# A change to a kernel

A Trainium2 kernel in raw Bass. Each change is traced through the code before it is run; then its result is given, and at the end why.

## The inputs

From the reference program:

~~~python
D_MODEL = 2048
BATCH = 1
SEQ = 256
DEPTH = 1
DEC_BATCH = 8
DEC_SEQ = 4
PAST_LEN = 1024
PAGE_SIZE = 128
HEAD_DIM = 128
N_MIX_HEADS = D_MODEL // HEAD_DIM
MEM_HEADS = 4
FOX_HEADS = (N_MIX_HEADS - MEM_HEADS) // 2
HGRN_HEADS = N_MIX_HEADS - MEM_HEADS - FOX_HEADS
FOX_W = FOX_HEADS * HEAD_DIM
HGRN_W = HGRN_HEADS * HEAD_DIM
MEM_W = MEM_HEADS * HEAD_DIM
MIX_W = FOX_W + HGRN_W + MEM_W
IN_W = 3 * FOX_W + FOX_HEADS + 4 * HGRN_W + MEM_W
MEM_TOKENS = 256
Q_BLOCK = 128
HGRN_CHUNK = 64
N_GROUPS = 4
EXPERTS_PER_GROUP = 8
N_EXPERTS = N_GROUPS * EXPERTS_PER_GROUP
EXPERT_FF = D_MODEL // 4
TOP_K = 2
MOE_BLOCK = 128
EPS = 1e-6
FOX_FORGET_BIAS = 2.0
kernel_name = 'hymba_fox_hgrn2_hier_moe_step'
~~~

The reference program's inputs, by name, type and shape:

~~~text
x_prompt: float32 [1, 256, 2048]
x_sample: float32 [8, 4, 2048]
cache_fox_k: float32 [1, 80, 128, 6, 128]
cache_fox_v: float32 [1, 80, 128, 6, 128]
cache_fox_logf: float32 [1, 80, 128, 6]
cache_mem_k: float32 [1, 8, 256, 4, 128]
cache_mem_v: float32 [1, 8, 256, 4, 128]
state_hgrn: float32 [1, 8, 6, 128, 128]
page_table: int32 [8, 8]
mem_prompt: float32 [1, 256, 2048]
g_attn_norm: float32 [1, 2048]
w_in: float32 [1, 2048, 5894]
b_fox_f: float32 [1, 6]
g_fox_q: float32 [1, 128]
g_fox_k: float32 [1, 128]
lb_logits: float32 [2, 768]
g_hgrn_out: float32 [1, 128]
g_mem_norm: float32 [1, 2048]
w_mem_kv: float32 [1, 2048, 1024]
g_mem_q: float32 [1, 128]
g_mem_k: float32 [1, 128]
w_out: float32 [1, 2048, 2048]
g_ffn_norm: float32 [1, 2048]
w_router_group: float32 [1, 2048, 4]
b_router_group: float32 [1, 4]
w_router_expert: float32 [1, 2048, 32]
b_router_expert: float32 [1, 32]
w_gate_e: float32 [1, 32, 2048, 512]
w_up_e: float32 [1, 32, 2048, 512]
w_down_e: float32 [1, 32, 512, 2048]
~~~

## The kernel

This version passes the check below. Parts that the changes do not touch are left out, as marked.

~~~python
from contextlib import ExitStack
import concourse.bass as bass
from concourse import mybir
D = 2048
P = 128
KC = D // P
SEQ = 256
NB, NL = 8, 4
NS = NB * NL
T = SEQ + NS
TILES = [(0, P), (P, P), (SEQ, NS)]
MEM = 256
HF, HG, HM = 6, 6, 4
FW, MW = HF * P, HM * P
IN_W = 7 * FW + HF + MW
FF_COL = 3 * FW
NPG, PG = 8, 128
POOL = 80
PAST = NPG * PG
KEYS = PAST + NS
CH = 16
NCH = SEQ // CH
NE, NG, EPG = 32, 4, 8
FFW = 512
FB = FFW // P
EPS = 1e-6
SCALE = float(P) ** -0.5
NEG = -1.0e30
HQ, HFG, HI, HGT, FQ, FK, FV, MQ = 0, 6, 12, 18, 24, 30, 36, 42
NBLK = 46
NN = HF + HF + HM + HM + HG
SLOTS = 64
PAIRS = NE // 2
UNITS_PAIR = 12
UPP = 11
def build(nc, x_prompt, x_sample, cache_fox_k, cache_fox_v, cache_fox_logf, cache_mem_k, cache_mem_v,
# ... lines 37 to 42 left out
    ALU, ACT, AX = mybir.AluOpType, mybir.ActivationFunctionType, mybir.AxisListType
    ds = bass.ds
# ... lines 45 to 59 left out
    with ctx:
        ctx.enter_context(nc.allow_non_contiguous_dma(reason="small vectors and column blocks"))
        def sb(name, shape, dt=f32):
            return ctx.enter_context(nc.sbuf_tensor(name, shape, dt))
        def sem(name):
            return ctx.enter_context(nc.semaphore(name))
        ident = sb("ident", [P, P])
# ... lines 67 to 69 left out
        causal = sb("causal", [P, P])
        sel48 = sb("sel48", [NB * HF, NB, HF, NL])
        causal4 = sb("causal4", [NL, NB, NS])
        rep4 = sb("rep4", [NL, HF, NL])
        batch_of = sb("batch_of", [NS, NB])
        chunk_of = sb("chunk_of", [P, P // CH])
        rows = sb("rows", [65, P])
# ... lines 77 to 84 left out
        G_ATT, G_MEM, G_FFN = cols[:, 0:KC], cols[:, KC:2 * KC], cols[:, 2 * KC:3 * KC]
# ... lines 86 to 89 left out
        def view(off, *dims):
            n = 1
            for d in dims:
                n *= d
            a = arena[:, off:off + n]
            if len(dims) == 2:
                return a.rearrange("p (a b) -> p a b", b=dims[1])
            if len(dims) == 3:
                return a.rearrange("p (a b c) -> p a b c", b=dims[1], c=dims[2])
            return a
        RAW = 0
        CAT = RAW + NBLK * T
        MRAW = CAT + KC * T
        MTOK = MRAW + 8 * MEM
        TOK = MTOK + 2 * 1024
        WORK = TOK + 9 * FW
        raw = view(RAW, NBLK, T)
# ... lines 107 to 109 left out
        cat = view(CAT, KC, T)
# ... lines 111 to 113 left out
        ktok, vtok = (view(TOK + n * 3 * FW, 3, FW) for n in range(2))
# ... lines 115 to 117 left out
        WEND = WORK + KC * T + 2 * KC * 384 + KC * HF
        def heads2(n):
            return view(TOK + n * 2 * T, 2, T)
# ... lines 121 to 135 left out
        vpages = view(WORK + 4 * FW, NPG, FW)
        keysT = view(WORK + 12 * FW, HF, PAST)
        dprob = view(WORK + 12 * FW + HF * PAST, KEYS)
        mk_in = view(MRAW, 2, MW)
        mv_in = view(MRAW + 2 * MW, 2, MW)
        mkeysT = view(MRAW + 4 * MW, HM, MEM)
        mprob = view(MRAW + 4 * MW + HM * MEM, MEM)
        dprobT = view(MRAW + 4 * MW + HM * MEM + MEM, 248)
        dpT = dprobT[:, 0:192].rearrange("p (g r) -> p g r", r=24)
        mpT = dprobT[:, 192:224].rearrange("p (g r) -> p g r", r=16)
        npT = dprobT[0:NS, 224:248]
        wo_slot = [view(o, KC, 256) for o in (RAW, WORK, WORK + 4096)]
        attnT = view(WORK + 9216, 2, T)
        h_tok = view(TOK, 3, D)
        UNIT = 4096
        LATE, LATE_END = 5 * UNIT, TOK
        HSC = TOK + 3 * D
        YT = HSC + 3 * D
        UNIT5 = YT + KC * T
        FREE = UNIT5 + UNIT
        unit = [view(o, UNIT) for o in (UNIT, 2 * UNIT, UNIT5, 0, 3 * UNIT, 4 * UNIT)]
        YB = (0, 1, 6, 7)
# ... lines 158 to 169 left out
        def late(*dims):
            nonlocal LATE
            n = 1
            for d in dims:
                n *= d
            LATE += n
            assert LATE <= LATE_END
            return view(LATE - n, *dims)
# ... lines 178 to 197 left out
        HTF = [(t, c, 4) for t in range(2) for c in range(0, KC, 4)] + [(2, 0, KC)]
        HT_FILLS = len(HTF)
        def ht_out(f):
            t, c, m = HTF[f]
            return PS[:, 4 * (f % 2), :].rearrange("p (c t) -> p c t", c=m)[:, :, 0:TILES[t][1]]
        q_rows = sb("q_rows", [P, HF * 28])
        mq_rows = sb("mq_rows", [P, HM * 20])
        sel_b = sb("sel_b", [NB * HF, HF * NL])
        causal_b = view(WORK + 12 * FW + HF * PAST + KEYS, NS)[0:NL]
        nmax = sb("nmax", [P, 4])
        psum_p = sb("psum_p", [P, 4])
# ... lines 209 to 219 left out
        decay = sb("decay", [NB * HF, KEYS])
# ... lines 221 to 223 left out
        PS = ctx.enter_context(nc.psum_tensor("PS", [P, 8, 512], f32))
# ... lines 225 to 347 left out
        v_loaded = sem("v_loaded")
# ... lines 349 to 351 left out
        q_clear = sem("q_clear")
        q_set = sem("q_set")
        d_scored = sem("d_scored")
        d_max = sem("d_max")
        d_exp = sem("d_exp")
        d_rcp = sem("d_rcp")
        d_prob = sem("d_prob")
        d_t = sem("d_t")
        d_tc = sem("d_tc")
        d_pv = sem("d_pv")
        d_out = sem("d_out")
        dve_step = sem("dve_step")
        NORM = [(mem_tok_in[:, 0], P, 3), (mem_tok_in[:, 1], P, 4),
                (x_tok[:, 0], P, 0), (x_tok[:, 1], P, 1), (x_tok[:, 2], NS, 2)]
        FILLS = [(n, c, 4) for n in range(4) for c in range(0, KC, 4)] + [(4, 0, KC)]
        def fill_out(f, w):
            n, c, m = FILLS[f]
            return PS[:, f % 8, :].rearrange("p (c t) -> p c t", c=m)[:, :, 0:w]
        NORMS = [(raw[:, FQ + h, :], T, 0) for h in range(HF)] + [(raw[:, FK + h, :], T, 1) for h in range(HF)] + \
# ... lines 371 to 373 left out
        TOKF = []
# ... lines 375 to 383 left out
        NTF = len(TOKF)
        UNITS = [(True, h, qb) for h in range(HF) for qb in range(2)] + \
                [(False, h, qb) for h in range(HM) for qb in range(2)]
        NU = len(UNITS)
        def width(u):
            fox, h, qb = UNITS[u]
            return (qb + 1) * P if fox else MEM
        ORDER = [3, 4, 5, 0, 1, 2]
        LAST = [FV + h for h in range(HF)] + [MQ + h for h in range(HM)]
        block = ctx.enter_context(nc.Block())
        @block.sync
        def _(sp):
# ... lines 396 to 432 left out
            sp.dma_start(fox_logf_p[0, 0].rearrange("(a t) h -> t a h", t=P), lftok[:, 0:2, :]).then_inc(out_done, 16)
            sp.dma_start(fox_logf_s[0].rearrange("b l h -> (b l) h"), lftok[0:NS, 2, :]).then_inc(out_done, 16)
            no += 2
            sp.dma_start(ptab_row[:, :], page_table.rearrange("(a b) g -> a (b g)", a=1)).then_inc(ptrow_in, 16)
            sp.wait_ge(ptrow_in, 16)
            def load_key_page(b, g, first=False):
                page = sp.value_load(ptab_row[0:1, ds(b * NPG + g, 1)], min_val=0, max_val=POOL - 1)
                if not first:
                    sp.wait_ge(kt_filled, b * 9 + (g - 8))
                sp.dma_start(kpage[g], k_pages[ds(page, 1)].rearrange("g t n -> t (g n)")).then_inc(k_in[g], 16)
            def load_mem_keys(b, first=False):
                if not first:
                    sp.wait_ge(kt_filled, b * 9)
                sp.dma_start(mk_in, cache_mem_k[0][ds(b, 1)].rearrange("b (a t) h d -> t (b a) (h d)", t=P)).then_inc(mk_loaded, 16)
            for g in (0, 1, 2, 5, 6, 7):
                load_key_page(0, g, True)
# ... lines 449 to 456 left out
            sp.wait_ge(hn_done, NN)
            sp.dma_start(wo_slot[0], w_out_d[:, :, 0:256]).then_inc(wo_in[0], 16)
            sp.wait_ge(d_pv, NB)
            for n in (1, 2):
                sp.dma_start(wo_slot[n], w_out_d[:, :, n * 256:(n + 1) * 256]).then_inc(wo_in[n], 16)
            sp.wait_ge(out_done, 16 * no)
            for t, (t0, n) in enumerate(TILES):
# ... lines 464 to 471 left out
            def load_unit(p, u, slot):
                x, half, which = u % 2, (u // 2) % 2, u // 4
                k = (KC, KC, FB)[which] // 2
                src = (w_gate_d, w_up_d, w_down_d)[which][ds(p * 2 + x, 1), :, half * k:(half + 1) * k, :]
                sp.dma_start(unit[slot].rearrange("p (k n) -> p k n", k=k), src.rearrange("e p k n -> p (e k) n")).then_inc(unit_in[slot], 16)
            def ring_loads(p):
                for u in range(UNITS_PAIR):
                    if u < 5:
                        sp.wait_ge(units_used, p * UPP - (4 - u))
                    elif u == 5:
                        sp.wait_ge(yst_filled, p * 4)
                    else:
                        sp.wait_ge(units_used, p * UPP + (u - 5))
                    load_unit(p, u, u % 6)
# ... lines 486 to 528 left out
        def _(pool):
            n_set = 0
            def fill(ap, v):
                nonlocal n_set
                pool.memset(ap, v).then_inc(consts_set, 1)
                n_set += 1
            def pick(ap, op, value, base, pattern, cm):
                nonlocal n_set
                pool.wait_ge(consts_set, n_set)
                pool.affine_select(out=ap, in_=ap, compare_op=op, fill=value, base=base, pattern=pattern,
                                   channel_multiplier=cm).then_inc(consts_set, 1)
                n_set += 1
# ... lines 541 to 557 left out
            pick(sel48[:, :, :, :], ALU.not_equal, 1.0, 0, [[-HF, NB], [-1, HF], [0, NL]], 1)
            pick(causal4[:, :, :], ALU.is_ge, NEG, 0, [[-NL, NB], [1, NS]], 0)
            pick(causal4[:, :, :], ALU.is_ge, NEG, 0, [[NL, NB], [-1, NS]], 1)
            pick(rep4[:, :, :], ALU.not_equal, 1.0, 0, [[0, HF], [-1, NL]], 1)
            pick(batch_of[:, :], ALU.is_ge, 0.0, 0, [[-NL, NB]], 1)
            pick(batch_of[:, :], ALU.is_ge, 0.0, NL - 1, [[NL, NB]], -1)
            pick(chunk_of[:, :], ALU.is_ge, 0.0, 0, [[-CH, P // CH]], 1)
# ... lines 565 to 574 left out
            def states_out(h):
                pool.wait_ge(ds_used, 10 * h + 8)
                pool.dma_start(hgrn_state_p[0, 0, h], states[:, NCH - 1, :]).then_inc(stp_out, 16)
                pool.wait_ge(ds_used, 10 * h + 10)
                pool.dma_start(hgrn_state_s[0, :, h].rearrange("b k v -> k b v"), s_in[h % 2]).then_inc(sts_out[h % 2], 16)
                if h + 2 < HG:
                    pool.wait_ge(sts_out[h % 2], 16 * (h // 2 + 1))
                    pool.dma_start(s_in[h % 2], state_hgrn[0, :, h + 2].rearrange("b k v -> k b v")).then_inc(s_loaded[h % 2], 16)
# ... lines 583 to 598 left out
            def load_values(b, first=False):
                for g in range(NPG):
                    page = pool.value_load(ptab_row[0:1, ds(b * NPG + g, 1)], min_val=0, max_val=POOL - 1)
                    if not first:
                        pool.wait_ge(d_pv, b)
                    pool.dma_start(vpages[:, g, :], v_pages[ds(page, 1)].rearrange("g t n -> t (g n)")).then_inc(v_loaded, 16)
                if first:
                    pool.wait_ge(pa_out, NU)
                else:
                    pool.wait_ge(d_pv, b)
                pool.dma_start(mv_in, cache_mem_v[0][ds(b, 1)].rearrange("b (a t) h d -> t (b a) (h d)", t=P)).then_inc(v_loaded, 16)
# ... lines 610 to 613 left out
        def _(act):
# ... lines 615 to 647 left out
            def block_out(n):
                act.wait_ge(blk_filled, 44 + n + 1)
                act.activation(raw[:, LAST[n], :], PS[:, n % 4, 0:T], ACT.Copy).then_inc(blk_drained, 1)
# ... lines 651 to 694 left out
            for n, (dst, m, srcs) in enumerate(TOKF):
                act.wait_ge(tk_filled, n + 1)
                act.activation(dst, PS[0:m, 2 + n % 2, 0:len(srcs) * P], ACT.Copy).then_inc(tk_drained, 1)
            act.wait_ge(c_filled, 1)
            act.activation(negc[:, :], PS[0:HF, 5, 0:SEQ], ACT.Copy, scale=-1.0).then_inc(negc_set, 1)
            act.wait_ge(dec_filled, 1)
            act.activation(decay[:, :], PS[0:NB * HF, 0:3, :].rearrange("p a b -> p (a b)")[:, 0:KEYS], ACT.Copy).then_inc(decay_set, 1)
            for s in range(NU + 2):
                if s < NU:
# ... lines 704 to 706 left out
                    act.activation(probs[:, s % 2, 0:width(s)], PS[:, s % 2, 0:width(s)], ACT.Exp, bias=nmax[:, s % 2:s % 2 + 1],
                                   accum_out=psum_p[:, s % 2:s % 2 + 1]).then_inc(pa_exp, 1)
                if s >= 2:
                    fox, h, qb = UNITS[s - 2]
                    act.wait_ge(pa_pv, s - 1)
                    act.activation(cat[:, h if fox else 12 + h, qb * P:(qb + 1) * P], PS[:, 4 + s % 2, 0:P], ACT.Copy).then_inc(pa_out, 1)
            def keys_out(b, u, first=False):
                for g in range(9):
                    bank = 2 * ((u + g) % 2)
                    if g == 0 and not first:
                        act.wait_ge(d_scored, b)
                    act.wait_ge(kt_filled, b * 9 + (g + 1))
                    src = PS[:, bank, :].rearrange("p (h t) -> p h t", t=P)
                    if g < NPG:
                        act.activation(keysT[:, 0:4, g * P:(g + 1) * P], src, ACT.Copy).then_inc(kt_act, 1)
                    else:
                        act.activation(mkeysT[:, 0:2, :], PS[:, bank, :].rearrange("p (h t) -> p h t", t=MEM), ACT.Copy).then_inc(kt_act, 1)
            def decode_exp(b, first=False):
                act.wait_ge(d_max, b + 1)
                if not first:
                    act.wait_ge(d_t, b)
                act.activation(dprob[0:24, :], PS[0:24, 4:7, :].rearrange("p a b -> p (a b)")[:, 0:KEYS], ACT.Exp, bias=nmax[0:24, 2:3],
                               accum_out=psum_p[0:24, 2:3])
                act.activation(mprob[0:16, :], PS[0:16, 6, 64:64 + MEM], ACT.Exp, bias=nmax[0:16, 3:4],
                               accum_out=psum_p[0:16, 3:4]).then_inc(d_exp, 1)
            def decode_out(b):
                act.wait_ge(d_pv, b + 1)
                act.activation(cat[:, 0:HF, ds(b * NL + SEQ, NL)], PS[:, 7, 256:280].rearrange("p (h q) -> p h q", q=NL), ACT.Copy)
                act.activation(cat[:, 12:16, ds(b * NL + SEQ, NL)], PS[:, 7, 280:296].rearrange("p (h q) -> p h q", q=NL), ACT.Copy).then_inc(d_out, 1)
            keys_out(0, 0, True)
            decode_exp(0, True)
            keys_out(1, 1)
            decode_out(0)
            with act.Fori(0, 3) as i:
                for u in range(2):
                    decode_exp(i * 2 + (u + 1))
                    keys_out(i * 2 + (u + 2), u)
                    decode_out(i * 2 + (u + 1))
            decode_exp(NB - 1)
            decode_out(NB - 1)
            for n in range(KC):
                act.wait_ge(wo_filled, n + 1)
                if n >= 2:
                    act.wait_ge(at_filled, n - 1)
                act.activation(attnT[:, n % 2, :], PS[:, n % 2, 0:T], ACT.Copy).then_inc(wo_drained, 1)
            act.wait_ge(h_added, 3 * KC)
            for t, (t0, n) in enumerate(TILES):
                if t:
                    act.wait_ge(h_ssq, t)
                act.activation(h_scaled[0:n, t, :], h_tok[0:n, t, :], ACT.Square, accum_out=ssq[0:n, 5 + t:6 + t]).then_inc(h_ssq, 1)
            act.wait_ge(h_ssq, 3)
            for t, (t0, n) in enumerate(TILES):
                act.activation(rstd[0:n, 5 + t:6 + t], ssq[0:n, 5 + t:6 + t], ACT.Sqrt, bias=eps_t[0:n, :], scale=1.0 / D).then_inc(h_sqrt, 1)
            for n, (o, i) in enumerate(((rw[:, :, 0:NG], rw[:, :, 0:NG]), (rw[:, :, 60:61], rw[:, :, 60:61]))):
                act.wait_ge(rt_sub, n + 1)
                act.activation(o, i, ACT.Exp).then_inc(rt_exp, 1)
            def pair_act(p):
                act.wait_ge(units_used, p * UPP + 4)
                act.activation(hS[:, :], PS[:, 0, :], ACT.Silu).then_inc(pair_silu, 1)
                act.wait_ge(ph_filled, p + 1)
                act.activation(hT.rearrange("p k s -> p (k s)"), PS[:, 6, :], ACT.Copy).then_inc(pair_hT, 1)
                act.wait_ge(g_filled, p + 1)
                act.activation(gate_slot[:, :], PS[:, 7, 0:T], ACT.Copy).then_inc(g_copied, 1)
                for n in (0, 2):
                    act.wait_ge(yst_filled, p * 4 + (n + 1))
                    act.activation(yslot[:, n * 512:(n + 1) * 512], PS[:, YB[n], :], ACT.Copy).then_inc(yst_act, 1)
            act.wait_ge(h_out, 48)
            with act.Fori(0, PAIRS) as p:
# ... lines 775 to 786 left out
        def _(dve):
            steps = [0]
            def step(ins):
                steps[0] += 1
                ins.then_inc(dve_step, 1)
                dve.wait_ge(dve_step, steps[0])
# ... lines 793 to 804 left out
            def drain(f):
                n, c, m = FILLS[f]
                w = NORM[n][1]
                dst, g = (memT, G_MEM) if n < 2 else (xT, G_ATT)
                t0 = (n if n < 2 else n - 2) * P
                dve.wait_ge(tT_filled, f + 1)
                dve.tensor_tensor(dst[:, c:c + m, t0:t0 + w], fill_out(f, w),
                                  g[:, c:c + m].rearrange("p (c a) -> p c a", a=1).to_broadcast([P, m, w]),
                                  ALU.mult).then_inc(tT_drained, 1)
# ... lines 814 to 839 left out
            def pr(a):
                return a[:, :, 0:SEQ].rearrange("p h (n t) -> p h n t", t=CH)
            def sa(a):
                return a[:, :, SEQ:T].rearrange("p h (n t) -> p h n t", t=NL)
            def packed(buf, j):
                return buf.rearrange("p h t -> p (h t)")[:, 0:2 * NCH * (CH - j)].rearrange("p (h n t) -> p h n t", h=2, n=NCH)
            S_OFF = [0, 64, 112, 144]
            def spacked(a, j):
                return a[:, S_OFF[j]:S_OFF[j] + 16 * (NL - j)].rearrange("p (h n t) -> p h n t", h=2, n=NB)
            with dve.Fori(0, 3) as g:
                n_step = 0
                def gstep(ins):
                    nonlocal n_step
                    n_step += 1
                    ins.then_inc(hg_step, 1)
                    dve.wait_ge(hg_step, g * G_STEPS + n_step)
# ... lines 856 to 863 left out
                def add_distance(j):
                    dve.wait_ge(intra_filled, g * 17 + (j + 1))
                    o = gO if j == 0 else gTmp
                    dve.tensor_tensor(pr(o)[:, :, :, j:CH], packed(PS[:, 6 + j % 2, :].rearrange("p (h t) -> p h t", h=2), j),
                                      pr(gV)[:, :, :, 0:CH - j], ALU.mult).then_inc(intra_used, 1)
                    dve.wait_ge(intra_used, g * 17 + (j + 2))
                    if j:
                        gstep(dve.tensor_tensor(pr(gO)[:, :, :, j:CH], pr(gO)[:, :, :, j:CH], pr(gTmp)[:, :, :, j:CH], ALU.add))
# ... lines 872 to 915 left out
            def ststep(ins):
                nonlocal n_st
                n_st += 1
                ins.then_inc(st_step, 1)
                dve.wait_ge(st_step, n_st)
            def add_inter(h):
                dve.wait_ge(oi_filled, h + 1)
                o = cat[:, 6 + h, CH:T]
                dve.tensor_tensor(o, o, PS[:, 7, CH:T], ALU.add).then_inc(o_added, 1)
# ... lines 925 to 969 left out
            step(dve.tensor_copy(lftok[:, 0:2, :], PS[:, 4, 0:2 * HF].rearrange("p (t h) -> p t h", h=HF)))
            dve.tensor_copy(lftok[0:NS, 2, :], PS[0:NS, 4, 2 * HF:3 * HF]).then_inc(lft_drained, 1)
            dve.wait_ge(lft_drained, 1)
            dve.tensor_tensor(lfm[:, :, :], lftok[0:NS, 2:3, :].to_broadcast([NS, NB, HF]),
                              batch_of[:, :].rearrange("p (b a) -> p b a", a=1).to_broadcast([NS, NB, HF]),
                              ALU.mult).then_inc(lfm_done, 1)
            for s in range(NU + 2):
# ... lines 977 to 989 left out
                if s < NU:
                    dve.wait_ge(pa_scored, s + 1)
                    if s >= 2:
                        dve.wait_ge(pa_exp, s - 1)
                    dve.tensor_reduce(nmax[:, s % 2:s % 2 + 1], PS[:, s % 2, 0:width(s)], AX.X, ALU.max, negate=True).then_inc(pa_max, 1)
            dve.memset(q_rows[:, :], 0.0).then_inc(q_clear, 1)
            dve.memset(mq_rows[:, :], 0.0).then_inc(q_clear, 1)
            dve.wait_ge(q_clear, 2)
            def queries(b, first=False):
                if not first:
                    dve.wait_ge(d_scored, b)
                q = ds(b * NL + SEQ, NL)
                dve.tensor_copy(q_rows[:, :].rearrange("p (h c) -> p h c", c=28)[:, :, 0:NL], raw[:, FQ:FQ + HF, q])
                dve.tensor_copy(mq_rows[:, :].rearrange("p (h c) -> p h c", c=20)[:, :, 0:NL], raw[:, MQ:MQ + HM, q])
                dve.tensor_copy(causal_b.rearrange("p (a k) -> p a k", a=1), causal4[:, ds(b, 1), :])
                dve.tensor_copy(sel_b[:, :].rearrange("p (a h q) -> p a h q", a=1, q=NL), sel48[:, ds(b, 1), :, :]).then_inc(q_set, 1)
            def keys_out(b, u, gs):
                for g in gs:
                    bank = 2 * ((u + g) % 2) + 1
                    dve.wait_ge(kt_filled, b * 9 + (g + 1))
                    if g < NPG:
                        dve.tensor_copy(keysT[:, 4:6, g * P:(g + 1) * P],
                                        PS[:, bank, 0:2 * P].rearrange("p (h t) -> p h t", t=P)).then_inc(kt_dve, 1)
                    else:
                        dve.tensor_copy(mkeysT[:, 2:4, :], PS[:, bank, :].rearrange("p (h t) -> p h t", t=MEM)).then_inc(kt_dve, 1)
            def decode_max(b):
                dve.wait_ge(d_scored, b + 1)
                dve.tensor_reduce(nmax[0:24, 2:3], PS[0:24, 4:7, :].rearrange("p a b -> p (a b)")[:, 0:KEYS], AX.X, ALU.max, negate=True)
                dve.tensor_reduce(nmax[0:16, 3:4], PS[0:16, 6, 64:64 + MEM], AX.X, ALU.max, negate=True).then_inc(d_max, 1)
            def decode_norm(b):
                dve.wait_ge(d_exp, b + 1)
                dve.reciprocal(psum_p[0:24, 2:3], psum_p[0:24, 2:3])
                dve.reciprocal(psum_p[0:16, 3:4], psum_p[0:16, 3:4]).then_inc(d_rcp, 1)
                dve.wait_ge(d_rcp, b + 1)
                dve.tensor_scalar(dprob[0:24, :], dprob[0:24, :], psum_p[0:24, 2:3], None, ALU.mult)
                dve.tensor_scalar(mprob[0:16, :], mprob[0:16, :], psum_p[0:16, 3:4], None, ALU.mult).then_inc(d_prob, 1)
            def probs_out(b, first=False):
                dve.wait_ge(d_t, b + 1)
                if not first:
                    dve.wait_ge(d_pv, b)
                dve.tensor_copy(dprobT[:, 0:224], PS[:, 7, 0:224])
                dve.tensor_copy(npT, PS[0:NS, 7, 224:248]).then_inc(d_tc, 1)
            queries(0, True)
            keys_out(0, 0, range(9))
            decode_max(0)
            queries(1)
            keys_out(1, 1, range(2))
            decode_norm(0)
            keys_out(1, 1, range(2, 9))
            probs_out(0, True)
            with dve.Fori(0, 3) as i:
                for u in range(2):
                    decode_max(i * 2 + (u + 1))
                    queries(i * 2 + (u + 2))
                    keys_out(i * 2 + (u + 2), u, range(2))
                    decode_norm(i * 2 + (u + 1))
                    keys_out(i * 2 + (u + 2), u, range(2, 9))
                    probs_out(i * 2 + (u + 1))
            decode_max(NB - 1)
            decode_norm(NB - 1)
            probs_out(NB - 1)
            dve.wait_ge(x_again, 48)
            for n in range(KC):
                for t, (t0, w) in enumerate(TILES):
                    dve.wait_ge(at_filled, n + 1)
# ... lines 1055 to 1057 left out
            for t, (t0, w) in enumerate(TILES):
                dve.wait_ge(h_sqrt, t + 1)
                step(dve.reciprocal(rstd[0:w, 5 + t:6 + t], rstd[0:w, 5 + t:6 + t]))
                dve.tensor_scalar(h_scaled[0:w, t, :], h_tok[0:w, t, :], rstd[0:w, 5 + t:6 + t], None, ALU.mult).then_inc(h_scl, 1)
                for f in range(HT_FILLS):
                    ft, c, m = HTF[f]
# ... lines 1064 to 1076 left out
            def bc(a, n):
                return a.to_broadcast([P, 3, n])
# ... lines 1079 to 1082 left out
            def one_hot(out, x, m, tmp):
                n = x.shape[2]
                step(dve.tensor_reduce(m, x, AX.X, ALU.max))
                step(dve.tensor_tensor(out, x, bc(m, n), ALU.is_equal))
                step(dve.tensor_tensor(out, out, first[:, :, 0:n], ALU.mult))
                step(dve.tensor_reduce(tmp, out, AX.X, ALU.max))
                step(dve.tensor_tensor(out, out, bc(tmp, n), ALU.is_equal))
# ... lines 1090 to 1130 left out
            def pick_pair(p):
                for t in range(3):
                    ins = dve.tensor_tensor(pick_tok[:, t, :, :], iota1.rearrange("p (a s) -> p a s", a=1).to_broadcast([P, 2, SLOTS]),
                                            slot_of[:, t, ds(p * 2, 2)].rearrange("p (x a) -> p x a", a=1).to_broadcast([P, 2, SLOTS]),
                                            ALU.is_equal)
                ins.then_inc(picked_set, 1)
            def gathered_out(p):
                for c in range(4):
                    dve.wait_ge(xg_filled, p * 4 + (c + 1))
                    dve.tensor_tensor(xgT[:, 4 * c:4 * c + 4, :], PS[:, 2 + c, :].rearrange("p (c s) -> p c s", s=2 * SLOTS),
                                      G_FFN[:, 4 * c:4 * c + 4].rearrange("p (c a) -> p c a", a=1).to_broadcast([P, 4, 2 * SLOTS]),
                                      ALU.mult).then_inc(xg_drained, 1)
# ... lines 1143 to 1213 left out
        def _(pe):
# ... lines 1215 to 1226 left out
            def project(bank, w, rhs, wt, c, m=P, between=None):
                for k in range(KC):
                    last = pe.matmul(PS[0:m, bank, 0:w], wt[:, k, c:c + m], rhs[:, k, :], start=(k == 0), stop=(k == KC - 1))
                    if between is not None and k < KC - 1:
                        between(k)
                last.then_inc(blk_filled, 1)
# ... lines 1233 to 1250 left out
            def intra(g, j):
                pe.wait_ge(qw_ready, g * CH + min(j + 1, CH))
                pe.wait_ge(intra_used, g * 17 + max(j, 1))
                rhs = gQW[j % 2].rearrange("p h t -> p (h t)")[:, 0:2 * NCH * (CH - j)] if j < CH else gS
                pe.matmul(PS[:, 6 + j % 2, 0:rhs.shape[1]], ones[:, :], rhs, start=True, stop=True).then_inc(intra_filled, 1)
# ... lines 1256 to 1261 left out
                        def between(k, b=b):
                            at = {3: 0, 7: 1, 11: 2, 13: 3}.get(k)
                            if b and at is not None and (at < 3 or b >= 4):
                                intra(g, 3 * (b - 1) + max(b - 4, 0) + at)
                        project(3 * half + n, T, xT, wslot[half], n * P, between=between)
            def values_by_token(f):
                t, c, m = f // 2, (f % 2) * 4, 4 - 2 * (f % 2)
                t0, w = TILES[t]
                if f >= 2:
                    pe.wait_ge(vt_drained, f - 1)
                for a in range(m):
                    last = pe.transpose(PS[0:w, 6 + f % 2, a * P:(a + 1) * P], raw[:, HI + c + a, t0:t0 + w], ident[:, :])
                last.then_inc(vt_filled, 1)
            def keys_by_token(h):
                if h:
                    pe.wait_ge(kt2_drained, h)
                else:
                    pe.wait_ge(vt_drained, 6)
                for t, (t0, w) in enumerate(TILES):
                    last = pe.transpose(PS[0:w, 6, t * P:(t + 1) * P], raw[:, HFG + h, t0:t0 + w], ident[:, :])
                last.then_inc(kt2_filled, 1)
# ... lines 1283 to 1297 left out
            def inter_sample(h):
                pe.wait_ge(s_loaded[h % 2], 16 * (h // 2 + 1))
                if h:
                    pe.wait_ge(o_added, h)
                for b in range(NB):
                    c = SEQ + b * NL
                    last = pe.matmul(PS[:, 7, c:c + NL], s_in[h % 2][:, b, :], raw[:, HQ + h, c:c + NL], start=True, stop=True)
                last.then_inc(os_filled, 1)
            def inter_prompt(h):
                pe.wait_ge(ds_used, 10 * h + 8)
                for n in range(1, NCH):
                    last = pe.matmul(PS[:, 7, n * CH:(n + 1) * CH], states[:, n - 1, :], raw[:, HQ + h, n * CH:(n + 1) * CH],
                                     start=True, stop=True)
                last.then_inc(oi_filled, 1)
# ... lines 1312 to 1411 left out
            pe.wait_ge(pa_out, NU)
            def keys_in(b, u, first=False):
                for g in range(9):
                    bank = 2 * ((u + g) % 2)
                    if g < NPG:
                        pe.wait_ge(k_in[g], b * 16 + (32 if g < 5 else 16))
                    else:
                        pe.wait_ge(mk_loaded, b * 16 + 16)
                    if g >= 2 or not first:
                        pe.wait_ge(kt_act, b * 9 + (g - 1))
                        pe.wait_ge(kt_dve, b * 9 + (g - 1))
                    if g < NPG:
                        for h in range(HF):
                            last = pe.transpose(PS[:, bank + h // 4, (h % 4) * P:(h % 4 + 1) * P],
                                                kpage[g][:, h * P:(h + 1) * P], ident[:, :])
                    else:
                        for h in range(HM):
                            for a in range(2):
                                c = ((h % 2) * 2 + a) * P
                                last = pe.transpose(PS[:, bank + h // 2, c:c + P], mk_in[:, a, h * P:(h + 1) * P], ident[:, :])
                    last.then_inc(kt_filled, 1)
            def decode_scores(b, first=False):
                pe.wait_ge(kt_act, b * 9 + 9)
                pe.wait_ge(kt_dve, b * 9 + 9)
                pe.wait_ge(q_set, b + 1)
                if not first:
                    pe.wait_ge(d_exp, b)
                for c in range(3):
                    w = 512 if c < 2 else NS
                    o = PS[0:24, 4 + c, 0:w]
                    for h in range(HF):
                        k = keysT[:, h, c * 512:c * 512 + w] if c < 2 else raw[:, FK + h, SEQ:T]
                        pe.matmul(o, q_rows[:, h * 24:(h + 1) * 24], k, start=(h == 0), stop=False)
                    pe.matmul(o, sel_b[:, :], decay[:, c * 512:c * 512 + w], start=False, stop=(c < 2))
                pe.matmul(o, rep4[:, :, :].rearrange("p h q -> p (h q)"), causal_b,
                          start=False, stop=True)
                for h in range(HM):
                    last = pe.matmul(PS[0:16, 6, 64:64 + MEM], mq_rows[:, h * 16:(h + 1) * 16], mkeysT[:, h, :],
                                     start=(h == 0), stop=(h == HM - 1))
                last.then_inc(d_scored, 1)
            def decode_values(b, first=False):
                pe.wait_ge(d_prob, b + 1)
                if not first:
                    pe.wait_ge(d_out, b)
                pe.matmul(PS[:, 7, 0:24], dprob[0:24, 0:P], ident[0:24, 0:24], start=True, stop=True)
                for g in range(1, NPG):
                    pe.transpose(PS[:, 7, g * 24:(g + 1) * 24], dprob[0:24, g * P:(g + 1) * P], ident[0:24, 0:24])
                for a in range(2):
                    pe.transpose(PS[:, 7, 192 + a * 16:192 + (a + 1) * 16], mprob[0:16, a * P:(a + 1) * P], ident[0:16, 0:16])
                pe.transpose(PS[0:NS, 7, 224:248], dprob[0:24, PAST:KEYS], ident[0:24, 0:24]).then_inc(d_t, 1)
                pe.wait_ge(d_tc, b + 1)
                pe.wait_ge(v_loaded, b * 144 + 144)
                for h in range(HF):
                    o = PS[:, 7, 256 + h * NL:256 + (h + 1) * NL]
                    for g in range(NPG):
                        pe.matmul(o, vpages[:, g, h * P:(h + 1) * P], dpT[:, g, h * NL:(h + 1) * NL], start=(g == 0), stop=False)
                    pe.matmul(o, vtok[0:NS, 2, h * P:(h + 1) * P], npT[:, h * NL:(h + 1) * NL], start=False, stop=True)
                for h in range(HM):
                    for a in range(2):
                        last = pe.matmul(PS[:, 7, 280 + h * NL:280 + (h + 1) * NL], mv_in[:, a, h * P:(h + 1) * P],
                                         mpT[:, a, h * NL:(h + 1) * NL], start=(a == 0), stop=(a == 1))
                last.then_inc(d_pv, 1)
            keys_in(0, 0, True)
            decode_scores(0, True)
            keys_in(1, 1)
            decode_values(0, True)
            decode_scores(1)
            with pe.Fori(0, 3) as i:
                for u in range(2):
                    keys_in(i * 2 + (u + 2), u)
                    decode_values(i * 2 + (u + 1))
                    decode_scores(i * 2 + (u + 2))
            decode_values(NB - 1)
            def by_token(n):
                pe.wait_ge(wo_drained, n + 1)
                if n >= 2:
                    pe.wait_ge(h_added, 3 * (n - 1))
                for t, (t0, w) in enumerate(TILES):
                    last = pe.transpose(PS[0:w, 2 + n % 2, t * P:(t + 1) * P], attnT[:, n % 2, t0:t0 + w], ident[:, :])
                last.then_inc(at_filled, 1)
            pe.wait_ge(d_out, NB)
            for n in range(KC):
                pe.wait_ge(wo_in[(n // 2) % 3], 16 * (n // 6 + 1))
# ... lines 1495 to 1527 left out
            def gather(p, chunks):
                for c in chunks:
                    o = PS[:, 2 + c // 4, (c % 4) * P:(c % 4 + 1) * P]
                    for t, (t0, w) in enumerate(TILES):
                        last = pe.matmul(o, h_scaled[0:w, t, c * P:(c + 1) * P], pick_tok[0:w, t, :, :].rearrange("p x s -> p (x s)"),
                                         start=(t == 0), stop=(t == 2))
                    if c % 4 == 3:
                        last.then_inc(xg_filled, 1)
# ... lines 1536 to 1652 left out
N_CONSTS = 26
G_STEPS = 42
_INS = ['x_prompt', 'x_sample', 'cache_fox_k', 'cache_fox_v', 'cache_fox_logf', 'cache_mem_k', 'cache_mem_v',
# ... lines 1656 to 1658 left out
_OUTS = [(1, 256, 2048), (8, 4, 2048), (1, 1, 256, 6, 128), (1, 1, 256, 6, 128), (1, 1, 256, 6), (1, 1, 6, 128, 128),
         (1, 1, 256, 4, 128), (1, 1, 256, 4, 128), (1, 8, 4, 6, 128), (1, 8, 4, 6, 128), (1, 8, 4, 6), (1, 8, 6, 128, 128)]
def kernel(**inputs):
# ... lines 1662 to 1667 left out
    for name in _INS:
        a = _np.ascontiguousarray(inputs[name])
        arrays[f"in_{name}_dram"] = a
        args.append(nc.dram_tensor(f"in_{name}_dram", a.shape, _mybir.dt.from_np(a.dtype), kind="ExternalInput").ap())
    for i, shape in enumerate(_OUTS):
        args.append(nc.dram_tensor(f"out_{i}_dram", shape, _mybir.dt.float32, kind="ExternalOutput").ap())
# ... lines 1674 to 1677 left out
~~~

## The check

Each version is built for the chip and then run in the instruction-level simulator with its race detector on. The run must end, and the outputs must be finite and agree with the reference within bounds. A version can fail by a data race, a semaphore race, a deadlock, NaN or inf, wrong values, a read of memory that it has not written, or a refusal by the build. The simulator fills memory that was never written with NaN and refuses most reads of bytes that still belong to an earlier tile. The race detector takes semaphore waits and drains, with what follows from them, as order. Queue order serves between TensorE's matmuls and transposes, except in the row-tile case below; on another engine it does not order a compute instruction's write after an earlier compute instruction's read, whatever the distance. It also counts as data races, when nothing orders them, two engines on one PSUM bank and 32-partition quadrant, reads included; two matmuls from different row tiles of one tiling mode into one bank and quadrant; and two Pool instructions in which different Q7 cores both read or both write the same 16 partitions, the cores being counted from each operand's start partition. A wait on an engine's compute instruction covers its earlier compute instructions. Most reads of SBUF or PSUM bytes last written under another tensor's name are refused, padding included.

## Change 1, to the kernel above

~~~diff
--- before.py
+++ after.py
@@ -70,7 +70,7 @@
         causal = sb("causal", [P, P])
         sel48 = sb("sel48", [NB * HF, NB, HF, NL])
         causal4 = sb("causal4", [NL, NB, NS])
-        rep4 = sb("rep4", [NL, HF, NL])
+        rep4 = sb("rep4", [NL, 8, NL])
         batch_of = sb("batch_of", [NS, NB])
         chunk_of = sb("chunk_of", [P, P // CH])
         rows = sb("rows", [65, P])
@@ -140,10 +140,8 @@
         mv_in = view(MRAW + 2 * MW, 2, MW)
         mkeysT = view(MRAW + 4 * MW, HM, MEM)
         mprob = view(MRAW + 4 * MW + HM * MEM, MEM)
-        dprobT = view(MRAW + 4 * MW + HM * MEM + MEM, 248)
-        dpT = dprobT[:, 0:192].rearrange("p (g r) -> p g r", r=24)
-        mpT = dprobT[:, 192:224].rearrange("p (g r) -> p g r", r=16)
-        npT = dprobT[0:NS, 224:248]
+        dprobT = view(4864, NPG + 3, P)
+        dout = view(4864 + (NPG + 3) * P, 3, P)
         wo_slot = [view(o, KC, 256) for o in (RAW, WORK, WORK + 4096)]
         attnT = view(WORK + 9216, 2, T)
         h_tok = view(TOK, 3, D)
@@ -200,9 +198,8 @@
         def ht_out(f):
             t, c, m = HTF[f]
             return PS[:, 4 * (f % 2), :].rearrange("p (c t) -> p c t", c=m)[:, :, 0:TILES[t][1]]
-        q_rows = sb("q_rows", [P, HF * 28])
-        mq_rows = sb("mq_rows", [P, HM * 20])
-        sel_b = sb("sel_b", [NB * HF, HF * NL])
+        q_rows = sb("q_rows", [P, HF + HM, 32])
+        sel_b = sb("sel_b", [NB * HF, 4, 32])
         causal_b = view(WORK + 12 * FW + HF * PAST + KEYS, NS)[0:NL]
         nmax = sb("nmax", [P, 4])
         psum_p = sb("psum_p", [P, 4])
@@ -355,7 +352,8 @@
         d_max = sem("d_max")
         d_exp = sem("d_exp")
         d_rcp = sem("d_rcp")
-        d_prob = sem("d_prob")
+        d_oc = sem("d_oc")
+        d_ot = sem("d_ot")
         d_t = sem("d_t")
         d_tc = sem("d_tc")
         d_pv = sem("d_pv")
@@ -457,6 +455,7 @@
             sp.wait_ge(hn_done, NN)
             sp.dma_start(wo_slot[0], w_out_d[:, :, 0:256]).then_inc(wo_in[0], 16)
             sp.wait_ge(d_pv, NB)
+            sp.wait_ge(d_ot, NB)
             for n in (1, 2):
                 sp.dma_start(wo_slot[n], w_out_d[:, :, n * 256:(n + 1) * 256]).then_inc(wo_in[n], 16)
             sp.wait_ge(out_done, 16 * no)
@@ -558,7 +557,7 @@
             pick(sel48[:, :, :, :], ALU.not_equal, 1.0, 0, [[-HF, NB], [-1, HF], [0, NL]], 1)
             pick(causal4[:, :, :], ALU.is_ge, NEG, 0, [[-NL, NB], [1, NS]], 0)
             pick(causal4[:, :, :], ALU.is_ge, NEG, 0, [[NL, NB], [-1, NS]], 1)
-            pick(rep4[:, :, :], ALU.not_equal, 1.0, 0, [[0, HF], [-1, NL]], 1)
+            pick(rep4[:, :, :], ALU.not_equal, 1.0, 0, [[0, 8], [-1, NL]], 1)
             pick(batch_of[:, :], ALU.is_ge, 0.0, 0, [[-NL, NB]], 1)
             pick(batch_of[:, :], ALU.is_ge, 0.0, NL - 1, [[NL, NB]], -1)
             pick(chunk_of[:, :], ALU.is_ge, 0.0, 0, [[-CH, P // CH]], 1)
@@ -725,25 +724,34 @@
                 act.wait_ge(d_max, b + 1)
                 if not first:
                     act.wait_ge(d_t, b)
-                act.activation(dprob[0:24, :], PS[0:24, 4:7, :].rearrange("p a b -> p (a b)")[:, 0:KEYS], ACT.Exp, bias=nmax[0:24, 2:3],
-                               accum_out=psum_p[0:24, 2:3])
-                act.activation(mprob[0:16, :], PS[0:16, 6, 64:64 + MEM], ACT.Exp, bias=nmax[0:16, 3:4],
-                               accum_out=psum_p[0:16, 3:4]).then_inc(d_exp, 1)
-            def decode_out(b):
+                    act.wait_ge(d_oc, b)
+                act.activation(dprob, PS[:, 4:7, :].rearrange("p a b -> p (a b)")[:, 0:KEYS], ACT.Exp, bias=nmax[:, 2:3],
+                               accum_out=psum_p[:, 2:3])
+                act.activation(mprob, PS[:, 6, 64:64 + MEM], ACT.Exp, bias=nmax[:, 3:4],
+                               accum_out=psum_p[:, 3:4]).then_inc(d_exp, 1)
+            def probs_out(b):
+                act.wait_ge(d_t, b + 1)
+                act.activation(dprobT[:, 0:4, :], PS[:, 4, :].rearrange("p (g r) -> p g r", r=P), ACT.Copy).then_inc(d_tc, 1)
+            def outputs_out(b):
                 act.wait_ge(d_pv, b + 1)
-                act.activation(cat[:, 0:HF, ds(b * NL + SEQ, NL)], PS[:, 7, 256:280].rearrange("p (h q) -> p h q", q=NL), ACT.Copy)
-                act.activation(cat[:, 12:16, ds(b * NL + SEQ, NL)], PS[:, 7, 280:296].rearrange("p (h q) -> p h q", q=NL), ACT.Copy).then_inc(d_out, 1)
+                act.wait_ge(d_rcp, b + 1)
+                act.activation(dout[:, 0, :], PS[:, 7, 0:P], ACT.Copy, scale=psum_p[:, 2:3])
+                act.activation(dout[0:64, 1, :], PS[0:64, 7, P:2 * P], ACT.Copy, scale=psum_p[0:64, 2:3])
+                act.activation(dout[:, 2, :], PS[:, 7, 2 * P:3 * P], ACT.Copy, scale=psum_p[:, 3:4]).then_inc(d_oc, 1)
             keys_out(0, 0, True)
             decode_exp(0, True)
             keys_out(1, 1)
-            decode_out(0)
+            probs_out(0)
+            outputs_out(0)
             with act.Fori(0, 3) as i:
                 for u in range(2):
                     decode_exp(i * 2 + (u + 1))
                     keys_out(i * 2 + (u + 2), u)
-                    decode_out(i * 2 + (u + 1))
+                    probs_out(i * 2 + (u + 1))
+                    outputs_out(i * 2 + (u + 1))
             decode_exp(NB - 1)
-            decode_out(NB - 1)
+            probs_out(NB - 1)
+            outputs_out(NB - 1)
             for n in range(KC):
                 act.wait_ge(wo_filled, n + 1)
                 if n >= 2:
@@ -992,17 +1000,21 @@
                     if s >= 2:
                         dve.wait_ge(pa_exp, s - 1)
                     dve.tensor_reduce(nmax[:, s % 2:s % 2 + 1], PS[:, s % 2, 0:width(s)], AX.X, ALU.max, negate=True).then_inc(pa_max, 1)
-            dve.memset(q_rows[:, :], 0.0).then_inc(q_clear, 1)
-            dve.memset(mq_rows[:, :], 0.0).then_inc(q_clear, 1)
+            dve.memset(q_rows[:, :, :], 0.0).then_inc(q_clear, 1)
+            dve.memset(sel_b[:, :, :], 0.0).then_inc(q_clear, 1)
             dve.wait_ge(q_clear, 2)
             def queries(b, first=False):
                 if not first:
                     dve.wait_ge(d_scored, b)
                 q = ds(b * NL + SEQ, NL)
-                dve.tensor_copy(q_rows[:, :].rearrange("p (h c) -> p h c", c=28)[:, :, 0:NL], raw[:, FQ:FQ + HF, q])
-                dve.tensor_copy(mq_rows[:, :].rearrange("p (h c) -> p h c", c=20)[:, :, 0:NL], raw[:, MQ:MQ + HM, q])
+                dve.tensor_copy(q_rows[:, 0:4, 0:NL], raw[:, FQ:FQ + 4, q])
+                dve.tensor_copy(q_rows[:, 4:HF, NL:2 * NL], raw[:, FQ + 4:FQ + HF, q])
+                dve.tensor_copy(q_rows[:, HF:HF + HM, 0:NL], raw[:, MQ:MQ + HM, q])
                 dve.tensor_copy(causal_b.rearrange("p (a k) -> p a k", a=1), causal4[:, ds(b, 1), :])
-                dve.tensor_copy(sel_b[:, :].rearrange("p (a h q) -> p a h q", a=1, q=NL), sel48[:, ds(b, 1), :, :]).then_inc(q_set, 1)
+                for j, m in ((0, 4), (1, HF - 4)):
+                    ins = dve.tensor_copy(sel_b[:, 0:m, j * NL:(j + 1) * NL].rearrange("p (a h) q -> p a h q", a=1),
+                                          sel48[:, ds(b, 1), 4 * j:4 * j + m, :])
+                ins.then_inc(q_set, 1)
             def keys_out(b, u, gs):
                 for g in gs:
                     bank = 2 * ((u + g) % 2) + 1
@@ -1014,40 +1026,44 @@
                         dve.tensor_copy(mkeysT[:, 2:4, :], PS[:, bank, :].rearrange("p (h t) -> p h t", t=MEM)).then_inc(kt_dve, 1)
             def decode_max(b):
                 dve.wait_ge(d_scored, b + 1)
-                dve.tensor_reduce(nmax[0:24, 2:3], PS[0:24, 4:7, :].rearrange("p a b -> p (a b)")[:, 0:KEYS], AX.X, ALU.max, negate=True)
-                dve.tensor_reduce(nmax[0:16, 3:4], PS[0:16, 6, 64:64 + MEM], AX.X, ALU.max, negate=True).then_inc(d_max, 1)
-            def decode_norm(b):
+                dve.tensor_reduce(nmax[:, 2:3], PS[:, 4:7, :].rearrange("p a b -> p (a b)")[:, 0:KEYS], AX.X, ALU.max, negate=True)
+                dve.tensor_reduce(nmax[:, 3:4], PS[:, 6, 64:64 + MEM], AX.X, ALU.max, negate=True).then_inc(d_max, 1)
+            def decode_sums(b):
                 dve.wait_ge(d_exp, b + 1)
-                dve.reciprocal(psum_p[0:24, 2:3], psum_p[0:24, 2:3])
-                dve.reciprocal(psum_p[0:16, 3:4], psum_p[0:16, 3:4]).then_inc(d_rcp, 1)
-                dve.wait_ge(d_rcp, b + 1)
-                dve.tensor_scalar(dprob[0:24, :], dprob[0:24, :], psum_p[0:24, 2:3], None, ALU.mult)
-                dve.tensor_scalar(mprob[0:16, :], mprob[0:16, :], psum_p[0:16, 3:4], None, ALU.mult).then_inc(d_prob, 1)
+                dve.reciprocal(psum_p[:, 2:4], psum_p[:, 2:4]).then_inc(d_rcp, 1)
             def probs_out(b, first=False):
                 dve.wait_ge(d_t, b + 1)
-                if not first:
-                    dve.wait_ge(d_pv, b)
-                dve.tensor_copy(dprobT[:, 0:224], PS[:, 7, 0:224])
-                dve.tensor_copy(npT, PS[0:NS, 7, 224:248]).then_inc(d_tc, 1)
+                dve.tensor_copy(dprobT[:, 4:NPG, :], PS[:, 5, :].rearrange("p (g r) -> p g r", r=P))
+                dve.tensor_copy(dprobT[:, NPG:NPG + 2, :], PS[:, 6, 0:2 * P].rearrange("p (g r) -> p g r", r=P))
+                dve.tensor_copy(dprobT[0:NS, NPG + 2, :], PS[0:NS, 6, 2 * P:3 * P]).then_inc(d_tc, 1)
+            def heads_out(b):
+                dve.wait_ge(d_ot, b + 1)
+                o = ds(b * NL + SEQ, NL)
+                dve.tensor_copy(cat[:, 0:4, o], PS[:, 7, 0:P].rearrange("p (h r) -> p h r", r=32)[:, :, 0:NL])
+                dve.tensor_copy(cat[:, 4:HF, o], PS[:, 7, P:P + 64].rearrange("p (h r) -> p h r", r=32)[:, :, NL:2 * NL])
+                dve.tensor_copy(cat[:, 12:16, o], PS[:, 7, 2 * P:3 * P].rearrange("p (h r) -> p h r", r=32)[:, :, 0:NL]).then_inc(d_out, 1)
             queries(0, True)
             keys_out(0, 0, range(9))
             decode_max(0)
             queries(1)
             keys_out(1, 1, range(2))
-            decode_norm(0)
+            decode_sums(0)
             keys_out(1, 1, range(2, 9))
-            probs_out(0, True)
+            probs_out(0)
             with dve.Fori(0, 3) as i:
                 for u in range(2):
                     decode_max(i * 2 + (u + 1))
                     queries(i * 2 + (u + 2))
+                    heads_out(i * 2 + u)
                     keys_out(i * 2 + (u + 2), u, range(2))
-                    decode_norm(i * 2 + (u + 1))
+                    decode_sums(i * 2 + (u + 1))
                     keys_out(i * 2 + (u + 2), u, range(2, 9))
                     probs_out(i * 2 + (u + 1))
             decode_max(NB - 1)
-            decode_norm(NB - 1)
+            heads_out(NB - 2)
+            decode_sums(NB - 1)
             probs_out(NB - 1)
+            heads_out(NB - 1)
             dve.wait_ge(x_again, 48)
             for n in range(KC):
                 for t, (t0, w) in enumerate(TILES):
@@ -1435,53 +1451,67 @@
                 pe.wait_ge(kt_dve, b * 9 + 9)
                 pe.wait_ge(q_set, b + 1)
                 if not first:
-                    pe.wait_ge(d_exp, b)
+                    pe.wait_ge(d_tc, b * 2)
                 for c in range(3):
                     w = 512 if c < 2 else NS
-                    o = PS[0:24, 4 + c, 0:w]
                     for h in range(HF):
+                        i = h % 4
                         k = keysT[:, h, c * 512:c * 512 + w] if c < 2 else raw[:, FK + h, SEQ:T]
-                        pe.matmul(o, q_rows[:, h * 24:(h + 1) * 24], k, start=(h == 0), stop=False)
-                    pe.matmul(o, sel_b[:, :], decay[:, c * 512:c * 512 + w], start=False, stop=(c < 2))
-                pe.matmul(o, rep4[:, :, :].rearrange("p h q -> p (h q)"), causal_b,
-                          start=False, stop=True)
+                        pe.matmul(PS[32 * i:32 * i + 32, 4 + c, 0:w], q_rows[:, h, :], k, start=(h < 4), stop=False)
+                    for i in range(4):
+                        pe.matmul(PS[32 * i:32 * i + 32, 4 + c, 0:w], sel_b[:, i, :], decay[:, c * 512:c * 512 + w],
+                                  start=False, stop=(c < 2))
+                for i in range(4):
+                    pe.matmul(PS[32 * i:32 * i + 32, 6, 0:NS], rep4[:, :, :].rearrange("p h q -> p (h q)"), causal_b,
+                              start=False, stop=True)
                 for h in range(HM):
-                    last = pe.matmul(PS[0:16, 6, 64:64 + MEM], mq_rows[:, h * 16:(h + 1) * 16], mkeysT[:, h, :],
-                                     start=(h == 0), stop=(h == HM - 1))
+                    last = pe.matmul(PS[32 * h:32 * h + 32, 6, 64:64 + MEM], q_rows[:, HF + h, :], mkeysT[:, h, :],
+                                     start=True, stop=True)
                 last.then_inc(d_scored, 1)
             def decode_values(b, first=False):
-                pe.wait_ge(d_prob, b + 1)
+                pe.wait_ge(d_exp, b + 1)
+                for g in range(NPG):
+                    pe.transpose(PS[:, 4 + g // 4, (g % 4) * P:(g % 4 + 1) * P], dprob[:, g * P:(g + 1) * P], ident[:, :])
+                for a in range(2):
+                    pe.transpose(PS[:, 6, a * P:(a + 1) * P], mprob[:, a * P:(a + 1) * P], ident[:, :])
+                pe.transpose(PS[0:NS, 6, 2 * P:3 * P], dprob[:, PAST:KEYS], ident[:, :]).then_inc(d_t, 1)
+                pe.wait_ge(d_tc, b * 2 + 2)
+                pe.wait_ge(v_loaded, b * 144 + 144)
                 if not first:
                     pe.wait_ge(d_out, b)
-                pe.matmul(PS[:, 7, 0:24], dprob[0:24, 0:P], ident[0:24, 0:24], start=True, stop=True)
-                for g in range(1, NPG):
-                    pe.transpose(PS[:, 7, g * 24:(g + 1) * 24], dprob[0:24, g * P:(g + 1) * P], ident[0:24, 0:24])
+                for hs in (range(4), range(4, HF)):
+                    for g in range(NPG + 1):
+                        for h in hs:
+                            i = h % 4
+                            o = PS[32 * i:32 * i + 32, 7, (h // 4) * P:(h // 4 + 1) * P]
+                            if g < NPG:
+                                pe.matmul(o, dprobT[:, g, 32 * i:32 * i + 32], vpages[:, g, h * P:(h + 1) * P], start=(g == 0), stop=False)
+                            else:
+                                pe.matmul(o, dprobT[0:NS, NPG + 2, 32 * i:32 * i + 32], vtok[0:NS, 2, h * P:(h + 1) * P], start=False, stop=True)
                 for a in range(2):
-                    pe.transpose(PS[:, 7, 192 + a * 16:192 + (a + 1) * 16], mprob[0:16, a * P:(a + 1) * P], ident[0:16, 0:16])
-                pe.transpose(PS[0:NS, 7, 224:248], dprob[0:24, PAST:KEYS], ident[0:24, 0:24]).then_inc(d_t, 1)
-                pe.wait_ge(d_tc, b + 1)
-                pe.wait_ge(v_loaded, b * 144 + 144)
-                for h in range(HF):
-                    o = PS[:, 7, 256 + h * NL:256 + (h + 1) * NL]
-                    for g in range(NPG):
-                        pe.matmul(o, vpages[:, g, h * P:(h + 1) * P], dpT[:, g, h * NL:(h + 1) * NL], start=(g == 0), stop=False)
-                    pe.matmul(o, vtok[0:NS, 2, h * P:(h + 1) * P], npT[:, h * NL:(h + 1) * NL], start=False, stop=True)
-                for h in range(HM):
-                    for a in range(2):
-                        last = pe.matmul(PS[:, 7, 280 + h * NL:280 + (h + 1) * NL], mv_in[:, a, h * P:(h + 1) * P],
-                                         mpT[:, a, h * NL:(h + 1) * NL], start=(a == 0), stop=(a == 1))
+                    for h in range(HM):
+                        last = pe.matmul(PS[32 * h:32 * h + 32, 7, 2 * P:3 * P], dprobT[:, NPG + a, 32 * h:32 * h + 32],
+                                         mv_in[:, a, h * P:(h + 1) * P], start=(a == 0), stop=(a == 1))
                 last.then_inc(d_pv, 1)
+            def decode_heads(b):
+                pe.wait_ge(d_oc, b + 1)
+                pe.transpose(PS[:, 7, 0:P], dout[:, 0, :], ident[:, :])
+                pe.transpose(PS[:, 7, P:P + 64], dout[0:64, 1, :], ident[0:64, 0:64])
+                pe.transpose(PS[:, 7, 2 * P:3 * P], dout[:, 2, :], ident[:, :]).then_inc(d_ot, 1)
             keys_in(0, 0, True)
             decode_scores(0, True)
             keys_in(1, 1)
             decode_values(0, True)
             decode_scores(1)
+            decode_heads(0)
             with pe.Fori(0, 3) as i:
                 for u in range(2):
                     keys_in(i * 2 + (u + 2), u)
                     decode_values(i * 2 + (u + 1))
                     decode_scores(i * 2 + (u + 2))
+                    decode_heads(i * 2 + (u + 1))
             decode_values(NB - 1)
+            decode_heads(NB - 1)
             def by_token(n):
                 pe.wait_ge(wo_drained, n + 1)
                 if n >= 2:
~~~

### Trace

1. Hunks, in order.
- `rep4` grows to [4,8,4].
- `dprobT` becomes [11,128] at arena word 4864 and `dout` [3,128] follows it; `dpT`, `mpT`, `npT` go.
- `q_rows` becomes [128,10,32] and `sel_b` [48,4,32]; `mq_rows` goes.
- `d_prob` goes; `d_oc` and `d_ot` are added.
- SP adds `wait_ge(d_ot, NB)`.
- The `rep4` pick pattern becomes `[0, 8]`.
- ACT: exp covers 128 partitions; new `probs_out` (bank 4) and `outputs_out` (bank 7 to `dout`).
- DVE: new `queries` layout, `decode_sums`, `probs_out` (banks 5, 6), `heads_out` (bank 7 to `cat`).
- PE: scores and values per 32-partition column tile, probability transposes into banks 4–6, new `decode_heads`.

2. Do the new views overlap live data? `dprobT` is words 4864–6272 and `dout` is 6272–6656. With T=288 these are `raw` blocks 16–23 (HI, HGT).
- FQ starts at 24·288=6912, so the FQ, FK and MQ blocks that decode reads are clear. `wo_slot[0]` ends at 4096.
- The first ACT write waits `d_t>=1`, which follows `d_exp`, then `d_max`. That covers all earlier DVE work. PE's `pa_out>=NU` wait covers earlier ACT work.
- `unit[0]` (4096–8192) overlaps both views. SP now holds at `d_ot>=8` before its later DMAs.
- The `kpage` placement and `expert_loads` are left out. The printed lines show no live overlap.

3. Is the score layout right? Heads 0–3 sit in columns 0:4 of `q_rows[:, h]`, heads 4–5 in columns 4:8, and the rest is zero from the memset.
- With `i = h % 4`, head 0 lands in rows 0–3 and head 4 in rows 4–7 of quadrant 0; head 5 lands in rows 36–39.
- `sel_b`: j=0 copies heads 0:4 to `[:,0:4,0:4]`, j=1 copies heads 4:6 to `[:,0:2,4:8]`. These are the same rows.
- `rep4` flattened is [4,32] with a one where partition equals q, so row 4k+q receives `causal_b[q]`.
- Padding rows score 0 on past keys, so max is 0 and the sum is at least 1024. No inf or NaN arises.

4. Written-bits in banks 4–6. The Trainium skill, "PSUM — Partial Sum Buffer", states that a first matmul clears bits, not data, over the bank and only the quadrants it writes.
- `start=(h < 4)` opens each quadrant once. Heads 4–5, `sel_b` and `rep4` then accumulate.
- The memory scores restart bank 6 only after the four `rep4` matmuls, at columns 64:320, so columns 0:32 keep their data.
- Exp reads 1056 columns: banks 4 and 5 whole, and bank 6 columns 0:32. All are written on 128 partitions.

5. Bank 7 groups. Heads 0–3 run g=0..8 to completion in columns 0:128. Heads 4–5 then start in quadrants 0–1, columns 128:256, and memory heads follow in columns 256:384.
- No start falls inside another group that is open in the same quadrant.
- `outputs_out` reads only partitions 0:64 of columns 128:256, exactly the part that was written.
- After the transposes, head 4 is in columns 132:136 and head 5 in 164:168. `heads_out` takes `[P:P+64]`, r=32, `NL:2*NL`, which matches.
- Scaling by the reciprocal per row after PV equals the removed normalisation.

6. Are the operands legal? Outputs start at partitions 0, 32, 64 and 96 with M=32.
- The Trainium skill, "TensorE: Matmul & The Clock Gate", lists those four starts as column tiles and measures 4×4 packing. It also notes an unsupported quadrant 3 in the `xbus_sel` table, a field it places off the matmul instruction on trn2.
- Every `lhsT` and `rhs` starts at partition 0 (K=128, 48, 32, 4), so no two row tiles meet in a bank.
- Transpose shapes fit: [128,32] to `PS[0:32,6,256:384]`, and [64,128] to `PS[:,7,128:192]` with a 64×64 identity.
- A per-partition scale on an activation is allowed. SBUF grows by about 740 bytes.

7. Is `d_tc` ambiguous with two incrementers? Each batch gives one increment from ACT and one from DVE, both after `d_t>=b+1`.
- PE waits 2, 4, …, 16 for b=0, 1, …, 7. Batch b+1's increments need `d_t>=b+2`, which PE issues only after that wait.
- So 2b+2 is met by one set only. `d_tc>=2b` in `decode_scores(b)` repeats the value that `decode_values(b-1)` already passed.

8. Bank sharing between engines.
- Banks 4–6: PE scores, `d_scored`, DVE max, `d_max`, ACT exp, `d_exp`, PE transposes, `d_t`. Then ACT reads bank 4 while DVE reads banks 5 and 6, which are different banks. `d_tc` releases the next scores.
- Bank 7: PE values, `d_pv`, ACT, `d_oc`, PE `decode_heads`, `d_ot`, DVE, `d_out>=b`, next values.
- Between them PE touches only banks 4–6 (`decode_scores`) and 0–3 (`keys_in`). Each hand-over has its wait.

9. Removed waits.
- `d_pv>=b` left DVE `probs_out`. The `d_t` transpose of batch b follows batch b−1's PV matmuls on PE, and a wait covers earlier instructions, so the `dprobT` overwrite stays ordered.
- `d_exp>=b` left `decode_scores(b)`, but `decode_values(b-1)` waited `d_exp>=b` earlier on PE. This also protects `nmax[:,2:4]` through `d_scored`.
- `psum_p[:,2:4]`: exp writes it, `d_exp` orders the reciprocal, `d_rcp` orders the scale read, and `d_oc>=b` precedes the next exp.
- `dout` is rewritten after `d_pv>=b+1`, which follows `decode_heads(b-1)`.
- `dprob` and `mprob` are rewritten after `d_t>=b`.

10. Can it deadlock?
- Batch 0: values(0) needs exp(0), then ACT `probs_out(0)` behind `keys_out(1)`, which `keys_in(1)` has already fed. DVE reaches `probs_out(0)` the same way.
- heads(0) needs `outputs_out(0)`, whose `d_rcp>=1` came from `decode_sums(0)`.
- Trip i=0, u=0: DVE runs max(1), queries(2) at `d_scored>=2`, then `heads_out(0)` at `d_ot>=1`. PE issues heads(0) before `keys_in(2)`, so DVE is free when `kt_dve>=19` is needed. values(1) finds `d_out=1`.
- Trip i=1, u=1 (b=4): `heads_out(3)` precedes `keys_out(5)` in the same pattern.
- Tail: the loop ends with `heads_out(5)`; max(7), `heads_out(6)`, sums(7), probs(7), `heads_out(7)` follow. values(7) needs `d_out>=7`, given by `heads_out(6)`.
- `d_ot`, `d_oc` and `d_out` each end at 8, meeting the SP and PE waits. No cycle forms.

11. Weighing. The printed lines show no certain fault. The remaining doubts rest on unprinted matter: the builder's handling of outputs at partition 96, the extra loop-indexed operands on DVE, and the `kpage` addresses. The riskiest new access is PE's `decode_heads` overwriting bank 7 that ACT has just read, closed by `pe.wait_ge(d_oc, b + 1)`. The reuse of words 4864–6656 by later loads is closed by `sp.wait_ge(d_ot, NB)`. The version is expected to pass, with a build refusal the next most likely outcome.

Verdict before the run: it passes the check (chance of passing: 60 in 100).

### Result

The version passed the check.

## Why change 1 passed

A near version failed with a data race:

~~~text
PsumBankConflict: PSUM bank conflict (core 0): Activation READ(PS) and the earlier DVE READ(PS) both use PSUM bank 6, partitions 0-31, and nothing orders them: the earlier instruction is DVE instruction #678 and engine Activation is only synchronized with DVE instructions through #674.
Prior Instruction I-3043 : DVE TensorCopy out=[dt.float32@arena_set+6144:[[45888, 32], [1, 128]]] in=[dt.float32@PS_set+3328:[[4096, 32], [1, 128]]]  update:S[d_tc]++1
Current Instruction I-1625 : ACT Activation out=[dt.float32@arena_set+5888:[[45888, 128], [1, 256]]] in=[dt.float32@PS_set+3072:[[4096, 128], [1, 256]], 0, 1, 0] func=ActivationFunctionType.Copy  update:S[d_tc]++1
~~~

From that version to this one:

~~~diff
--- before.py
+++ after.py
@@ -732,6 +732,5 @@
             def probs_out(b):
                 act.wait_ge(d_t, b + 1)
-                act.activation(dprobT[:, 0:4, :], PS[:, 4, :].rearrange("p (g r) -> p g r", r=P), ACT.Copy)
-                act.activation(dprobT[:, NPG:NPG + 2, :], PS[:, 6, 0:2 * P].rearrange("p (g r) -> p g r", r=P), ACT.Copy).then_inc(d_tc, 1)
+                act.activation(dprobT[:, 0:4, :], PS[:, 4, :].rearrange("p (g r) -> p g r", r=P), ACT.Copy).then_inc(d_tc, 1)
             def outputs_out(b):
                 act.wait_ge(d_pv, b + 1)
@@ -1036,4 +1035,5 @@
                 dve.wait_ge(d_t, b + 1)
                 dve.tensor_copy(dprobT[:, 4:NPG, :], PS[:, 5, :].rearrange("p (g r) -> p g r", r=P))
+                dve.tensor_copy(dprobT[:, NPG:NPG + 2, :], PS[:, 6, 0:2 * P].rearrange("p (g r) -> p g r", r=P))
                 dve.tensor_copy(dprobT[0:NS, NPG + 2, :], PS[0:NS, 6, 2 * P:3 * P]).then_inc(d_tc, 1)
             def heads_out(b):
~~~

The tightest place is the drain of the transposed probabilities. After `d_t` reaches b+1, ACT's `probs_out` and DVE's `probs_out` run with no wait on each other, so they may not share a PSUM bank and quadrant. The Trainium skill, "PSUM — Partial Sum Buffer", states that two engines on one bank and 32-partition quadrant collide, reads and disjoint columns included, and that colliding readers mostly get wrong data. The check has the same rule.

Here ACT reads only `PS[:, 4, :]`. DVE reads bank 5 and both pieces of bank 6, `PS[:, 6, 0:2 * P]` and `PS[0:NS, 6, 2 * P:3 * P]`. The line that keeps this right is `dve.tensor_copy(dprobT[:, NPG:NPG + 2, :], PS[:, 6, 0:2 * P]...)`.

The near version gave that copy to ACT. I-1625 reads offset 3072 = 6·512, 256 columns on 128 partitions, into word 5888 = 4864 + 8·128, block `NPG`. I-3043 reads offset 3328 = 3072 + 256 on 32 partitions, into word 6144, block `NPG + 2`. The columns are disjoint, but both use bank 6, partitions 0-31, and each waits only on `d_t`; both then increment `d_tc`, which PE alone waits on. Moving the copy to DVE leaves bank 6 with one reader in that window.

The trace in hindsight. Step 8 decided it: after `d_t`, "ACT reads bank 4 while DVE reads banks 5 and 6", the split that the near version broke. Step 2 rested on left-out lines for `kpage` and the later loads into `unit[0]`, and step 6 on the builder accepting outputs at partition 96. The pass settles for the build and simulator, not the chip, that partition-96 outputs and the loop-indexed DVE operands are accepted and that no overlap of words 4864–6656 was flagged. Step 11 named bank 7 as riskiest; the near run shows the drain of banks 4–6 was the place that broke.

To carry over. When a change splits the evacuation of one PSUM result between ACT and DVE behind the same semaphore, list the bank and quadrant of every read on each engine. Disjoint columns of one bank and quadrant still conflict, so give each bank a single reader or add a wait between the two.
